# A change to a kernel

A Trainium2 kernel in Tile. Each change is traced through the code before it is run; then its result is given, and at the end why.

## The inputs

From the reference program:

~~~python
D_MODEL = 1024
BATCH = 1
SEQ = 512
DEPTH = 2
A_HEADS = 8
A_HEAD_DIM = 64
A_V_DIM = 2 * A_HEAD_DIM
A_WIDTH = A_HEADS * A_V_DIM
B_HEADS = 8
B_QK_DIM = 64
B_V_DIM = 128
B_WIDTH = B_HEADS * B_V_DIM
CONV_WIDTH = 4
CHUNK = 64
Q_BLOCK = 128
ROPE_THETA = 10000.0
EPS = 1e-6
NEG_INIT = -1e30
SPLITS = (
    A_HEADS * 2 * A_HEAD_DIM,
    A_HEADS * 2 * A_HEAD_DIM,
    A_WIDTH,
    A_WIDTH,
    2 * B_HEADS * B_QK_DIM,
    B_WIDTH,
    B_HEADS,
    B_HEADS,
    B_WIDTH,
    B_WIDTH,
    D_MODEL,
    D_MODEL,
)
D_IN = sum(SPLITS)
kernel_name = 'hybrid_diffattn_mlstm_gated_block'
_drawn_inputs = setup_inputs
def setup_inputs(seed: int = 0) -> dict:
    key = jax.random.key(seed)
    ks = jax.random.split(key, 16)
    f32 = jnp.float32
    x = jax.random.normal(ks[0], (BATCH, SEQ, D_MODEL), f32)
    offsets = jax.random.randint(ks[1], (BATCH, 1), 0, 4096, dtype=jnp.int32)
    positions = (offsets + jnp.arange(SEQ, dtype=jnp.int32)[None, :]).astype(jnp.int32)
    norm_g = 1.0 + 0.02 * jax.random.normal(ks[2], (DEPTH, D_MODEL), f32)
    w_in = jax.random.normal(ks[3], (DEPTH, D_MODEL, D_IN), f32) * D_MODEL ** -0.5
    q_norm_g = 1.0 + 0.02 * jax.random.normal(ks[4], (DEPTH, A_HEAD_DIM), f32)
    k_norm_g = 1.0 + 0.02 * jax.random.normal(ks[5], (DEPTH, A_HEAD_DIM), f32)
    lambda_qk = 0.1 * jax.random.normal(ks[6], (DEPTH, 4, A_HEAD_DIM), f32)
    attn_norm_g = 1.0 + 0.02 * jax.random.normal(ks[7], (DEPTH, A_V_DIM), f32)
    w_out_a = jax.random.normal(ks[8], (DEPTH, A_WIDTH, D_MODEL), f32) * A_WIDTH ** -0.5
    conv_w = jax.random.normal(ks[9], (DEPTH, CONV_WIDTH, 2 * B_HEADS * B_QK_DIM), f32) * CONV_WIDTH ** -0.5
    conv_b = 0.02 * jax.random.normal(ks[10], (DEPTH, 2 * B_HEADS * B_QK_DIM), f32)
    igate_b = 0.1 * jax.random.normal(ks[11], (DEPTH, B_HEADS), f32)
    fgate_b = jnp.linspace(3.0, 6.0, B_HEADS, dtype=f32)[None, :] + 0.1 * jax.random.normal(ks[12], (DEPTH, B_HEADS), f32)
    mlstm_norm_g = 1.0 + 0.02 * jax.random.normal(ks[13], (DEPTH, B_V_DIM), f32)
    w_out_b = jax.random.normal(ks[14], (DEPTH, B_WIDTH, D_MODEL), f32) * B_WIDTH ** -0.5
    w_o = jax.random.normal(ks[15], (DEPTH, D_MODEL, D_MODEL), f32) * D_MODEL ** -0.5
    return {'x': x, 'positions': positions, 'norm_g': norm_g, 'w_in': w_in, 'q_norm_g': q_norm_g,
            'k_norm_g': k_norm_g, 'lambda_qk': lambda_qk, 'attn_norm_g': attn_norm_g, 'w_out_a': w_out_a,
            'conv_w': conv_w, 'conv_b': conv_b, 'igate_b': igate_b, 'fgate_b': fgate_b,
            'mlstm_norm_g': mlstm_norm_g, 'w_out_b': w_out_b, 'w_o': w_o}
def setup_inputs(seed=0):
    import zlib
    import numpy as np
    out = dict(_drawn_inputs(seed))
    spreads = {}
    factors = {'norm_g': 3.05,
     'q_norm_g': 8.0,
     'k_norm_g': 7.38,
     'attn_norm_g': 8.0,
     'conv_b': 7.973,
     'igate_b': 64.0,
     'mlstm_norm_g': 8.0}
    for name, (base, spread) in spreads.items():
        noise = np.random.default_rng([zlib.crc32(name.encode()), seed]).standard_normal(out[name].shape)
        drawn = base * np.exp(spread * noise) if base else spread * noise
        out[name] = __import__('jax').numpy.asarray(drawn.astype(out[name].dtype))
    for name, factor in factors.items():
        out[name] = (out[name] * factor).astype(out[name].dtype)
    return out
~~~

## The kernel

This version passes the check below. Parts that the changes do not touch are left out, as marked.

~~~python
import heapq
import math
from contextlib import ExitStack
import concourse.bass as bass
import concourse.tile as tile
from concourse import mybir
from concourse._compat import with_exitstack
F32 = mybir.dt.float32
F32R = mybir.dt.float32r
I32 = mybir.dt.int32
AF = mybir.ActivationFunctionType
ALU = mybir.AluOpType
AX = mybir.AxisListType
PSUM = bass.MemoryType.PSUM
DRAM = bass.MemoryType.DRAM
P = 128
S = 512
D = 1024
NT = S // P
KT = D // P
EPS = 1e-6
NEG = -1e30
MAGIC = 12582912.0
C_ID, C_MA, C_MD, C_IF, C_SEL = 0, 128, 256, 384, 416
C_N = 424
G_AN, G_MN, G_CW, G_CB, G_FB, G_IB = 0, 1, 2, 34, 42, 43
G_N = 44
B_QK, B_LAM, B_N = 0, 128, 384
TUNE = {
# ... lines 30 to 40 left out
    "a0": 23,
    "ap": 18,
    "a4": 4,
    "ml": (1, 10, 11, 11, 13, 28),
    "ahead": 3,
# ... lines 46 to 52 left out
    "pwait": 0.2,
    "wdiff": 3673.3,
    "wsp": 3,
    "wa": (0, 0, 1, 0),
    "wb": (8, 56, 3, 1),
    "wahead": 4,
    "kact": (0, 2),
# ... lines 60 to 79 left out
def piece_keys():
    keys = []
    for c in range(4):
        keys += [("qk", c, kk) for kk in range(4)]
    for n in ("av", "bv", "wo"):
        for c in range(2):
            keys += [(n, c, kk) for kk in range(4)]
    for n in ("az", "bqk", "bo", "bz", "ga", "gb", "woa", "wob"):
        keys += [(n, m) for m in range(8)]
    return keys
KEYS = piece_keys()
KIDX = {k: i for i, k in enumerate(KEYS)}
class Recorder:
    ACT_SET = {"Exp": (0, 6), "Tanh": (0,), "Ln": (6,), "Sin": (9,)}
    SET_NAME = {0: "exp_and_others", 6: "natural_log_exp_and_others", 9: "trig_and_small"}
    def __init__(self, tc):
        self.tc, self.nc = tc, tc.nc
        self.ops = []
        self.acc = {}
        self.tiles = {}
        self.rings = {}
        self.bank = {}
        self.regions = {}
        self.pe_time = 0.0
    class Engine:
        def __init__(self, rec, name, eng):
            self._r, self._n, self._e = rec, name, eng
        def __getattr__(self, fn):
            def call(*a, **k):
                self._r.add(self._n, self._e, fn, a, k)
            return call
    def engine(self, name, eng):
        return Recorder.Engine(self, name, eng)
    def tile(self, pool, bufs, shape, dt, tag, name):
        t = pool.tile(shape, dt, tag=tag, name=name)
        self.own(t, (id(pool), tag), bufs)
        return t
    def own(self, t, ring, bufs):
        r = self.rings.setdefault(ring, {"all": [], "bufs": bufs})
        r["all"].append(t.tensor.name)
        self.tiles[t.tensor.name] = {"ring": ring, "ops": []}
    def region(self, ap):
        t = ap.tensor
        pat = tuple((st, n) for st, n in ap.ap)
        k = (tuple(t.shape), ap.offset, pat)
        if k not in self.regions:
            free = math.prod(k[0][1:])
            p0, np_ = ap.offset // free, pat[0][1]
            off = [ap.offset % free]
            for st, n in pat[1:]:
                if st in (1, -1) and n > 32:
                    off = [o + st * i for o in off for i in list(range(0, n, 32)) + [n - 1]]
                elif st:
                    off = [o + st * i for o in off for i in range(n)]
            mask = quad = 0
            for o in off:
                mask |= 1 << (o >> 5)
            for q in range(p0 // 32, (p0 + np_ - 1) // 32 + 1):
                quad |= 1 << q
            self.regions[k] = quad, mask
        return (t.name,) + self.regions[k]
    def add(self, eng, e, fn, a, k):
        i = len(self.ops)
# ... lines 143 to 183 left out
        rows = None
# ... lines 185 to 188 left out
    def cost(eng, fn, a, k):
        def cols(ap):
            n = 1
            for x in list(ap.shape)[1:]:
                n *= x
            return n
        def ps(ap):
            return isinstance(ap, bass.AP) and ap.space == PSUM
        n = cols(a[0])
# ... lines 198 to 229 left out
    def rate(o):
        src = o["a"][1]
        if o["k"].get("accum_op") is not None:
            return 150.0
        return 175.0 if src.space != DRAM or src.tensor.name.startswith("rows") else 360.0
    LAT = {("ACT", "DVE"): 131, ("ACT", "PE"): 262, ("ACT", "ACT"): 153, ("DVE", "ACT"): 130, ("DVE", "PE"): 240, ("DVE", "DVE"): 127,
           ("PE", "ACT"): 197, ("PE", "DVE"): 196, ("PE", "PE"): 0}
    def schedule(self):
# ... lines 238 to 277 left out
        free = dict.fromkeys(engs, 0.0)
        rt = [0.0] * n
        end = [0.0] * n
        dma = 0.0
# ... lines 282 to 284 left out
        def admit(i):
            for t in ops[i]["tiles"]:
                if not t["live"]:
                    r = rings[t["ring"]]
                    if not r["free"] or r["next"][-1] != t["name"]:
                        return None
            s = rt[i]
            for t in ops[i]["tiles"]:
                if not t["live"]:
                    s = max(s, min(rings[t["ring"]]["free"])[0])
            return s
        todo = [i for i in range(n) if not left[i]]
        cand = dict.fromkeys(engs)
        while len(order) < n:
# ... lines 299 to 340 left out
            if e in at_rows:
                if o["rows"] != at_rows[e]:
                    s = max(s, free[e] + 115.0)
                at_rows[e] = o["rows"]
            if e == "ACT":
                sets = self.ACT_SET.get(self.func(o))
                if sets and table not in sets:
                    s = max(s, free[e] + 1283.0)
                    table = sets[0]
                    load = table
            free[e] = s + c
            end[i] = s + c
            if o["fn"] == "dma_start":
                size = 4.0
                for x in list(o["a"][0].shape):
                    size *= x
                go = s + c if e == "POOL" else s
                dma = max(dma, go) + size / self.rate(o)
                end[i] = max(dma, go) + 2000.0
            for t in o["tiles"]:
                r = rings[t["ring"]]
                if not t["live"]:
                    t["live"] = True
                    cand = dict.fromkeys(engs)
                    m = min(r["free"])
                    r["free"].remove(m)
                    t["old"] = m[1]
                    r["next"].pop()
                    t["rel"] = 0.0
                t["left"] -= 1
                t["rel"] = max(t["rel"], end[i] + 200.0)
                if not t["left"]:
                    r["free"].append((t["rel"], t["name"]))
                    cand = dict.fromkeys(engs)
            o["load"] = load
# ... lines 376 to 382 left out
        self.end = end
        return [i for _, _, i in order]
    @staticmethod
    def func(o):
        f = [str(x) for x in o["a"] if "ActivationFunctionType" in str(type(x))]
        return f[0].split(".")[-1] if f else "Copy"
    def lat(self, a, b):
        return self.LAT.get((a["eng"], b["eng"]), 130 if a["eng"] != "POOL" else 400)
    def issue(self):
        order = self.schedule()
        self.nc.scalar.preload_act_table_set(self.SET_NAME[6])
        for i in order:
            o = self.ops[i]
            if o["load"] is not None:
                self.tc.keep_in_program_order(self.nc.scalar.preload_act_table_set(self.SET_NAME[o["load"]]))
            self.tc.keep_in_program_order(getattr(o["e"], o["fn"])(*o["a"], **o["k"]))
@with_exitstack
def kernel_body(ctx, tc, x, pos, wp, wg, cst, par, pb, ngb, out):
# ... lines 401 to 403 left out
    class Pool:
        def __init__(self, name, bufs, space=None):
            kw = {} if space is None else {"space": space}
            self.p, self.bufs, self.n = ctx.enter_context(tc.tile_pool(name=name, bufs=bufs, **kw)), bufs, name
        def tile(self, shape, dt, name, tag=None, bufs=None):
            kw = {} if bufs is None else {"bufs": bufs}
            t = self.p.tile(shape, dt, tag=tag or name, name=name, **kw)
            rec.own(t, (self.n, tag or name), bufs or self.bufs)
            return t
# ... lines 413 to 416 left out
    s5 = Pool("s5", 4)
# ... lines 418 to 422 left out
    ps_tr = Pool("ps_tr", 1, PSUM)
    ps_av = Pool("ps_av", 1, PSUM)
    dram = Pool("dram", 1, DRAM)
    V, A, T = rec.engine("DVE", nc.vector), rec.engine("ACT", nc.scalar), rec.engine("PE", nc.tensor)
    SY = rec.engine("SP", nc.sync)
    G = rec.engine("POOL", nc.gpsimd)
    def t2(name, dt=F32):
        return s2.tile([P, S], dt, tag="s2", name=name)
    def t5(shape, name, dt=F32):
        return s5.tile(shape, dt, tag="s5", name=name)
    def small(n, name, dt=F32):
        return sm.tile([P, n], dt, tag=f"sm{n}", name=name)
    def split(hi, lo, src):
        A.copy(hi, src)
        V.tensor_tensor(lo, src, hi.bitcast(F32), ALU.subtract)
    def mm3(dst, ah, al, bh, bl, first, last, **kw):
        T.matmul(dst, ah, bh, start=first, stop=False, **kw)
        T.matmul(dst, ah, bl, start=False, stop=False, **kw)
        T.matmul(dst, al, bh, start=False, stop=last, **kw)
    xcur = big.tile([P, NT, D], F32, tag="big", name="x0")
    xv = x.rearrange("(t p) d -> p t d", p=P)
    ct = cp.tile([P, C_N], F32, name="ct")
    posi = cp.tile([P, NT], I32, name="posi")
    ng0 = qkp.tile([P, D], F32, tag="q2", name="ng0")
    pt = [cp.tile([P, G_N], F32, name=f"par{l}") for l in range(depth)]
    def late_loads():
        SY.dma_start(posi, pos)
        for l in range(depth):
            SY.dma_start(pt[l], par[l])
    ident = ct[:, C_ID : C_ID + P]
    mask_a = ct[:, C_MA : C_MA + P]
    mask_d = ct[:, C_MD : C_MD + P]
    ones = cp.tile([P, P], F32R, name="ones")
    V.memset(ones.bitcast(F32), 1.0)
    epsc = cp.tile([P, 1], F32, name="epsc")
    V.memset(epsc, EPS)
    eps64 = cp.tile([P, 1], F32, name="eps64")
    V.memset(eps64, 64 * EPS)
    lneps = cp.tile([P, 1], F32, name="lneps")
    V.memset(lneps, math.log(EPS))
    zeroc = cp.tile([P, 1], F32, name="zeroc")
    V.memset(zeroc, 0.0)
    rows = dram.tile([16, S], F32, name="rows")
    if TUNE["warm"]:
        pw = ps_acc.tile([P, S], F32, tag="acc", name="warm")
# ... lines 468 to 471 left out
    cosv = cp.tile([P, NT, 32], F32, name="cosv")
    sinv = cp.tile([P, NT, 32], F32, name="sinv")
    def rope_tables():
        NF = NT * 32
        def flat(t):
            return t.rearrange("p a b -> p (a b)")
# ... lines 478 to 480 left out
        for tt in range(NT):
# ... lines 482 to 492 left out
        for _ in range(3):
# ... lines 494 to 510 left out
    def at(t, fn):
        state["n"] += 1
        heapq.heappush(due, (t, state["n"], fn))
    def defer(dt, fn):
        at(state["t"] + dt, fn)
    def run_due():
        fn = heapq.heappop(due)[2]
        if fn() is False:
            at(state["t"] + 1, fn)
    def until(done):
        n = 0
        while not done():
            run_due()
            n += 1
            assert n < 20000
    def room(n):
        return state["q2"] + n <= TUNE["slots"]
    def take(n, keep=lambda: 0):
        until(lambda: room(n + keep()))
        state["q2"] += n
    def give(n):
        state["q2"] -= n
    def q2(name):
        return qkp.tile([P, 2, S], F32R, tag="q2", name=name)
    def q2w(name, dt=F32R):
        return qkp.tile([P, D], dt, tag="q2", name=name)
    def half_zero(name, r):
        t = q2(name)
        G.memset(t[64 * (1 - r) : 64 * (2 - r)].bitcast(F32), 0.0)
        return t
    x1d = dram.tile([S, D], F32, name="x1d")
    def layer_events(l):
        lam_init = 0.8 - 0.6 * math.exp(-0.3 * l)
        par_l = pt[l]
        st = {}
        xres = x if l == 0 else x1d
        last_layer = l == depth - 1
        def layer_consts():
            pbt = t2(f"pb{l}")[:, :B_N]
            SY.dma_start(pbt, pb[l])
            ctab = cp.tile([P, NT, 2, 64], F32, tag="ctab", name=f"ctab{l}")
            stab = cp.tile([P, NT, 2, 64], F32, tag="stab", name=f"stab{l}")
            for i in range(2):
                g = pbt[:, B_QK + 64 * i : B_QK + 64 * i + 64]
                f8 = 8.0 if i else 1.0
                for hf in range(2):
                    gh = g[:, 32 * hf : 32 * hf + 32]
                    go = g[:, 32 * (1 - hf) : 32 * (1 - hf) + 32]
                    V.scalar_tensor_tensor(ctab[:, :, i, 32 * hf : 32 * hf + 32], cosv, f8, gh.unsqueeze(1).to_broadcast([P, NT, 32]), ALU.mult, ALU.mult)
                    V.scalar_tensor_tensor(
                        stab[:, :, i, 32 * hf : 32 * hf + 32], sinv, -f8 if hf == 0 else f8, go.unsqueeze(1).to_broadcast([P, NT, 32]), ALU.mult, ALU.mult
                    )
            st["ctab"], st["stab"] = ctab, stab
            lq = t2(f"lq{l}")[:, :128]
            lamv = pbt[:, B_LAM : B_LAM + 256].rearrange("p (a b d) -> p a b d", a=2, b=2)
            V.tensor_tensor(lq.rearrange("p (a d) -> p a d", a=2), lamv[:, :, 0, :], lamv[:, :, 1, :], ALU.mult)
            ld = small(2, f"ld{l}")
            V.tensor_reduce(ld, lq.rearrange("p (a d) -> p a d", a=2), AX.X, ALU.add)
            A.activation(ld, ld, AF.Exp)
            ml = cp.tile([P, 2], F32, tag=f"ml{l}", name=f"ml{l}")
            V.memset(ml[:, 0:1], 1.0)
# ... lines 572 to 574 left out
            gc = cp.tile([P, 2], F32, tag=f"gc{l}", name=f"gc{l}")
# ... lines 576 to 578 left out
        def norm_in():
            st["hh"] = big.tile([P, KT, S], F32R, tag="hh", name=f"hh{l}")
            st["hl"] = big.tile([P, KT, S], F32R, tag="hl", name=f"hl{l}")
            st["ss"] = cp.tile([P, NT], F32, tag=f"ss{l}", name=f"ss{l}")
            if l == 0:
                st["ng"] = ng0
            else:
                take(1)
                st["ng"] = q2w(f"ng{l}", F32)
                SY.dma_start(st["ng"], ngb[l])
        def norm_stat(tt):
            st[("junk", tt)] = t5([P, D], f"junk{l}_{tt}")
            A.activation(st[("junk", tt)], state["x"][tt], AF.Square, accum_out=st["ss"][:, tt : tt + 1])
        def norm_scale(tt):
            rs = st["ss"][:, tt : tt + 1]
            A.activation(rs, rs, AF.Ln, scale=1.0 / D, bias=epsc)
            A.activation(rs, rs, AF.Exp, scale=-0.5)
            for hf in range(2):
                cs = slice(hf * S, (hf + 1) * S)
                V.scalar_tensor_tensor(st[("junk", tt)][:, cs], state["x"][tt][:, cs], rs, st["ng"][:, cs], ALU.mult, ALU.mult)
            if l:
                give(1)
        def norm_back(tt):
# ... lines 602 to 604 left out
            for hf in range(2):
                pst = (ps_tr if hf == 0 else ps_av).tile([P, 4, P], F32, tag="tr" if hf == 0 else "av", name=f"ht{l}_{tt}_{hf}")
# ... lines 607 to 614 left out
        def tok_piece(key, lhs, done):
            n, c, kk = key
            def run(wh, wl):
                if kk == 0:
                    st[("acc", n, c)] = [ps_acc.tile([P, S], F32, tag="acc", name=f"{n}{l}_{c}_{t}") for t in range(NT)]
# ... lines 620 to 630 left out
        def feat_piece(key, rhs, done):
            n, m = key
            def run(wh, wl):
                acc = ps_acc.tile([P, S], F32, tag="acc", name=f"{n}{l}_{m}")
                wh3 = wh.rearrange("p (k n) -> p k n", k=KT)
                wl3 = wl.rearrange("p (k n) -> p k n", k=KT)
                for k in range(KT):
                    bh, bl = rhs(k)
                    mm3(acc, wh3[:, k, :], wl3[:, k, :], bh, bl, k == 0, k == KT - 1)
                    if k % 2 and k < KT - 1:
                        yield
                done(m, acc)
                yield
            return ("P", key, run)
        def h_tok(k, tt):
            return st["hh"][:, k, tt * P : (tt + 1) * P], st["hl"][:, k, tt * P : (tt + 1) * P]
        def h_all(k):
            return st["hh"][:, k, :], st["hl"][:, k, :]
        def o_all(k):
            until(lambda: st.get("heads") == 8)
            return st["o", k][:, 0, :], st["o", k][:, 1, :]
        CHAIN = {"P1": "X", "P6": "X", "P7": "X", "P4": "X", "P5": "Y", "P3": "Y", "P2": "Z"}
        LEFT = {"P1": "A00", "P2": "A01", "P3": "S4", "P4": "A11", "P5": "S1", "P6": "S2", "P7": "S3"}
        def seven(name, lhs, out, over):
            loc = {}
            seq = TUNE["prods"].split()
            def post(prod, t):
                X, Y, Z = (loc.get(c) for c in "XYZ")
                if prod == "P1":
                    if t == 0:
                        take(1)
                        loc["s1"] = q2w(f"s1_{name}{l}", F32)
                    A.copy(loc["s1"][:, S * t : S * t + S], X[t])
                elif prod == "P5":
# ... lines 665 to 680 left out
            def piece(prod, a):
                def run(wh, wl):
                    c = CHAIN[prod]
                    first = prod in ("P1", "P5", "P2")
                    if first and a == 0:
                        loc[c] = [ps_acc.tile([P, S], F32, tag="acc", name=f"{name}{l}_{prod}_{t}") for t in range(2)]
# ... lines 687 to 699 left out
        def u_half(op, k, t):
            ts = slice(t * P, t * P + P)
            if op == "A00":
                return tuple(x[:, st["ui"][k], ts] for x in st["uA"])
            w, o = {"A01": ("uB", 0), "A11": ("uB", 256), "S4": ("uY", 0), "S1": ("uY", 256), "S3": ("uZ", 0), "S2": ("uZ", 256)}[op]
            i = st["ui"][k]
            return tuple(x[:, i % 2, o + t * P : o + t * P + P] for x in st[w, i // 2])
        def u_over(prod):
            give({"P1": 2, "P3": 4, "P7": 4, "P4": 4}.get(prod, 0))
        def qk_done(c, tt, acc):
            if tt == 0:
                names = ("qs0", "qs1", "ks0", "ks1")
                if c % 2 == 0:
                    until(lambda: c == 0 or st.get(("A", 1), 0) > 5)
                    xt = big.tile([P, 8, S], F32R, tag="big", name=f"qk{l}_{c}x")
# ... lines 715 to 720 left out
                st[("rq", c)] = cp.tile([P, NT, 8], F32, tag=f"rq{c % 2}", name=f"rq{l}_{c}")
# ... lines 722 to 725 left out
            if tt in TUNE["qsq"]:
                for i in range(8):
                    A.activation(sq[:, 64 * i : 64 * i + 64], acc[:, 64 * i : 64 * i + 64], AF.Square, accum_out=ss[:, i : i + 1])
            else:
                A.activation(sq, acc, AF.Square)
                V.tensor_reduce(ss, sq.rearrange("p (g d) -> p g d", d=64), AX.X, ALU.add)
            rq = t2(f"rot{l}_{c}_{tt}")
            r2 = sq
            a4 = acc.rearrange("p (i g d) -> p i g d", i=2, g=4)
            q4 = rq.rearrange("p (i g d) -> p i g d", i=2, g=4)
            s4 = r2.rearrange("p (i g d) -> p i g d", i=2, g=4)
            ctab, stab = st["ctab"], st["stab"]
            V.tensor_tensor(q4, a4, ctab[:, tt].unsqueeze(2).to_broadcast([P, 2, 4, 64]), ALU.mult)
            for hf in range(2):
                o = 32 * hf
                V.tensor_tensor(
                    s4[:, :, :, o : o + 32],
                    a4[:, :, :, 32 - o : 64 - o],
                    stab[:, tt, :, o : o + 32].unsqueeze(2).to_broadcast([P, 2, 4, 32]),
                    ALU.mult,
                )
            V.tensor_tensor(rq, rq, r2, ALU.add)
            st[("rot", tt % 2)] = rq
            if tt % 2 == 0:
                return
            both = st["qss"]
            rqv = st[("rq", c)][:, tt - 1 : tt + 1, :].rearrange("p a b -> p (a b)")
            y = small(16, f"qy{l}_{c}_{tt}")
            A.activation(y, both, AF.Ln, bias=eps64)
            A.activation(y, y, AF.Exp, scale=-0.5)
            t = small(16, f"qt{l}_{c}_{tt}")
            V.tensor_tensor(t, y, y, ALU.mult)
# ... lines 758 to 760 left out
            for t in (tt - 1, tt):
                qk_back(c, t, st[("rot", t % 2)])
        def qk_back(c, tt, rq):
            k3 = rq[:, 256:512].rearrange("p (g d) -> p g d", d=64)
            rk = st[("rq", c)][:, tt, 4:8].unsqueeze(2).to_broadcast([P, 4, 64])
            if tt in TUNE["kact"]:
                for g in range(4):
                    A.activation(k3[:, g, :], k3[:, g, :], AF.Copy, scale=st[("rq", c)][:, tt, 4 + g : 5 + g])
            else:
                V.tensor_tensor(k3, k3, rk, ALU.mult)
            def back():
                pst = ps_tr.tile([P, 4, P], F32, tag="tr", name=f"qkt{l}_{c}_{tt}")
                for g in range(4):
                    T.transpose(pst[:, g, :], rq[:, g * P : (g + 1) * P], ident)
                ts = slice(tt * P, (tt + 1) * P)
                q0, q1, k0, k1 = (t[:, :, ts] for t in st[("qs", c)])
                kl0, kl1 = (t[:, :, ts] for t in st[("kl", c)])
                L, H = slice(0, 64), slice(64, 128)
                for q, k, kl, a, b in ((q0, k0, kl0, L, H), (q1, k1, kl1, H, L)):
                    A.copy(q[a], pst[a, 0:2, :])
                    V.tensor_tensor(q[b], pst[a, 0:2, :], q[a].bitcast(F32), ALU.subtract)
                    A.copy(k[a], pst[a, 2:4, :])
                    A.copy(k[b], pst[a, 2:4, :])
                    V.tensor_tensor(kl[a], pst[a, 2:4, :], k[a].bitcast(F32), ALU.subtract)
                st[("qkn", c)] = tt + 1
            defer(TUNE["qkt"], back)
        def v_done(tag):
            def f(c, tt, acc):
                take(1)
                v = q2(f"{tag}{l}_{c}_{tt}")
                st[(tag, c, tt)] = v
                split(v[:, 0, :], v[:, 1, :], acc)
            return f
        def silu2(dst, acc, name):
            t = t2(name)
            A.activation(t, acc, AF.Tanh, scale=0.5)
            V.scalar_tensor_tensor(dst, t, 1.0, acc, ALU.add, ALU.mult)
        def az_done(m, acc):
            if m > 1:
                until(lambda: st.get(("A", m - 2), 0) > 9)
            g = gp.tile([P, S], F32, tag="gate", name=f"saz{l}_{m}")
            silu2(g, acc, f"taz{l}_{m}")
            st[("az", m)] = g
        def bo_done(m, acc):
            until(lambda: st.get(("A", 6 + m), 0) > 9 if m < 2 else st.get(("M", m - 2), 0) > 5)
            g = gp.tile([P, S], F32, tag="gate", name=f"sbo{l}_{m}")
            A.activation(g, acc, AF.Tanh, scale=0.5)
            st[("bg", m)] = g
        def bz_done(m, acc):
            z = t2(f"sbz{l}_{m}")
            silu2(z, acc, f"tbz{l}_{m}")
            g = st[("bg", m)]
            V.scalar_tensor_tensor(g, g, 1.0, z, ALU.add, ALU.mult)
            st[("bgd", m)] = True
        def ga_done(m, acc):
            if "ua" not in st:
                until(lambda: st.get(("A", 5), 0) > 5)
                st["ua"] = big.tile([P, 8, S], F32, tag="big", name=f"ua{l}")
            A.activation(st["ua"][:, m, :], acc, AF.Tanh, scale=0.5)
            st[("ua", m)] = st["ua"][:, m, :]
        def woa_done(m, acc):
            st["nwoa"] = st.get("nwoa", 0) + 1
            if st["nwoa"] == 8:
                give(8)
            ua = st[("ua", m)]
            V.scalar_tensor_tensor(ua, ua, 1.0, acc, ALU.add, ALU.mult)
        def gb_done(m, acc):
            if m < 2:
                until(lambda: st.get(("M", 6 + m), 0) > 5)
            g = gp.tile([P, S], F32, tag="gate", name=f"sgb{l}_{m}")
            A.activation(g, acc, AF.Tanh, scale=0.5)
            st[("gb", m)] = g
        def wob_done(m, acc):
            n = st["nu"] = st.get("nu", -1) + 1
            g, u = st[("gb", m)], st["ua"][:, m, :]
            V.scalar_tensor_tensor(g, g, 1.0, acc, ALU.add, ALU.mult)
            V.tensor_tensor(u, g, u, ALU.add)
            st["ud", m] = True
            if st.get(("ud", (m + 4) % 8)):
                st.setdefault("up", []).append(m % 4)
            if n == 7:
                give(8)
            while len(st.get("up", [])) > len(st.get("ui", {})) and (n == 7 or len(st.get("ui", {})) < 2):
                u_forms(st["up"][len(st.setdefault("ui", {}))])
        def u_forms(k):
# ... lines 846 to 854 left out
            L, H = slice(0, 256), slice(256, S)
# ... lines 856 to 887 left out
        def bqk_done(m, acc):
# ... lines 889 to 898 left out
            L, H = slice(0, 64), slice(64, 128)
            n = 2 * grp + pl
            def keep():
                return 0 if st.get("nwoa", 0) else 8 - st.get("heads", 0)
# ... lines 903 to 918 left out
        def gate_piece():
            def run(wh, wl):
                acc = ps_acc.tile([P, S], F32, tag="acc", name=f"gt{l}")
                w3 = wh.rearrange("p (k n) -> p k n", k=KT)
                for k in range(KT):
                    bh, bl = h_all(k)
                    T.matmul(acc, w3[:, k, :], bh, start=k == 0, stop=False)
                    T.matmul(acc, w3[:, k, :], bl, start=False, stop=k == KT - 1)
                    if k % 2 and k < KT - 1:
                        yield
                gates(acc)
                yield
            return ("P", "gate", run)
        def gates(acc):
            R = slice(0, 8)
# ... lines 934 to 939 left out
            def logsig():
                pst = ps_tr.tile([P, NT * 8], F32, tag="tr", name=f"gft{l}")
# ... lines 942 to 958 left out
                def rest():
                    lf = ps_tr.tile([P, S], F32, tag="tr", name=f"glf{l}")[R]
# ... lines 961 to 974 left out
                    def back():
                        pst = ps_tr.tile([P, NT, 8], F32, tag="tr", name=f"gct{l}")
                        for i in range(NT):
                            T.transpose(pst[:, i, :], iv[:, i * P : (i + 1) * P], ident[0:8, 0:8])
                        gcol = cp.tile([P, NT, 8], F32, tag="gcol", name=f"gcol{l}")
                        A.copy(gcol, pst)
                        st["gcol"] = gcol
# ... lines 982 to 986 left out
            def step(i):
                def f():
                    prev = st.get((name[0], name[1] - 1), len(fns))
                    if pos[0] != i or not need(i) or (i == 0 and name[1] and prev < TUNE["gate" + name[0]]):
                        return False
                    fns[i]()
                    pos[0] = i + 1
                    st[name] = i + 1
                return f
            for i, dt in enumerate(offs):
                at(t0 + dt, step(i))
        OFF = (0, 512, 1024, 896)
        def attn_head(h, t0):
            c, hl, g = h // 2, h % 2, h // 4
            loc = {}
            def qk(j):
                n = P * (j + 1)
                sc = ps_sc.tile([P, 2, S], F32, tag="sc", name=f"sc{l}_{h}_{j}")
                qs = slice(j * P, (j + 1) * P)
                q, k, kl = st[("qs", c)][0:2], st[("qs", c)][2:4], st[("kl", c)]
                for r in range(2):
                    T.matmul(sc[:, r, :n], q[r][:, hl, qs], k[r][:, hl, :n], start=True, stop=False)
                    T.matmul(sc[:, r, :n], q[r][:, hl, qs], kl[r][:, hl, :n], start=False, stop=True)
                if j == 3 and hl:
                    give(2 if c % 2 == 0 else 6)
                dg = sc[:, :, n - P : n]
                V.tensor_tensor(dg, dg, mask_a.unsqueeze(1).to_broadcast([P, 2, P]), ALU.add)
                mx = small(2, f"mx{l}_{h}_{j}")
                V.tensor_reduce(mx, sc[:, :, :n], AX.X, ALU.max)
                rq = st[("rq", c)][:, j, 2 * hl : 2 * hl + 2]
                V.scalar_tensor_tensor(mx, mx, -1.0, rq, ALU.mult, ALU.mult)
                p = t5([P, 2, S], f"p{l}_{h}_{j}")
                sums = small(2, f"sums{l}_{h}_{j}")
                for r in range(2):
                    A.activation(p[:, r, :n], sc[:, r, :n], AF.Exp, bias=mx[:, r : r + 1], scale=rq[:, r : r + 1], accum_out=sums[:, r : r + 1])
                V.reciprocal(sums, sums)
                V.tensor_tensor(sums, sums, st["ml"], ALU.mult)
                if j in TUNE["actp"]:
                    A.activation(p[:, 1, :n], p[:, 1, :n], AF.Copy, scale=sums[:, 1:2])
                else:
                    V.tensor_scalar(p[:, 1, :n], p[:, 1, :n], sums[:, 1:2], None, ALU.mult)
                V.scalar_tensor_tensor(p[:, 0, :n], p[:, 0, :n], sums[:, 0:1], p[:, 1, :n], ALU.mult, ALU.add)
                loc["p", j] = p
            def tr(j):
                if j == 0:
                    loc["uh"] = t5([P, 1280], f"uh{l}_{h}", F32R)
                    loc["ul"] = t5([P, 1280], f"ul{l}_{h}", F32R)
                pst = ps_tr.tile([P, 4, P], F32, tag="tr", name=f"ut{l}_{h}_{j}")
                for k in range(j + 1):
                    T.transpose(pst[:, k, :], loc["p", j][:, 0, k * P : (k + 1) * P], ident)
                uh, ul = (loc[n].rearrange("p (b c) -> p b c", c=P) for n in ("uh", "ul"))
                bs = slice(j, j + 3 * min(j, 2) + 1, 3)
                split(uh[:, bs, :], ul[:, bs, :], pst[:, : min(j, 2) + 1, :])
                if j == 3:
                    split(uh[:, 7, :], ul[:, 7, :], pst[:, 3, :])
            def av():
                loc["av"] = o = ps_av.tile([P, S], F32, tag="av", name=f"av{l}_{h}")
# ... lines 1044 to 1055 left out
            def fin():
                take(1)
                st["o", h] = q2(f"oa{l}_{h}")
                o = loc["av"]
                r = ms_back(loc["ms"], f"a{l}_{h}", None)
                V.scalar_tensor_tensor(r, o, st["gc"][:, 0:1], r, ALU.mult, ALU.mult)
                V.tensor_tensor(r, r, st[("az", h)], ALU.mult)
                split(st["o", h][:, 0, :], st["o", h][:, 1, :], r)
                st["heads"] = h + 1
            def msq():
                loc["ms"] = ms_front(loc["av"], f"a{l}_{h}", h in TUNE["foldA"])
# ... lines 1067 to 1069 left out
            def need(i):
                if i in (0, 1, 3, 5) and st.get(("qkn", c), 0) < (1, 2, 0, 3, 0, 4)[i]:
                    return False
                if i == 8 and (("av", g, 3) not in st or st.get(("A", h - 1), 10) < 10):
                    return False
                return not (i == 9 and (("az", h) not in st or not room(1)))
            chain(("A", h), t0, o, fns, need)
        def fold(a, name):
            L, H = slice(0, 64), slice(64, 128)
            b = t2(f"fb_{name}")[L]
            yield b
            hl = t2(f"fo_{name}", F32R)
            V.tensor_tensor(a[L], a[L], b, ALU.add)
            A.copy(hl[L], a[L])
            V.tensor_tensor(hl[H], a[L], hl[L].bitcast(F32), ALU.subtract)
            yield [hl]
        def hi_lo(a, name):
            sh, sl = t2(f"msh_{name}", F32R), t2(f"msl_{name}", F32R)
            split(sh, sl, a)
            return [sh, sl]
        def psum_over(dst, parts):
            for i, t in enumerate(parts):
                T.matmul(dst, ones, t, start=i == 0, stop=i == len(parts) - 1)
        def ms_front(o, name, folded):
            sq = t2(f"ms_{name}")
            if not folded:
                A.activation(sq, o, AF.Square)
                return sq, hi_lo(sq, name)
            f = fold(sq, name)
            A.activation(sq[0:64], o[0:64], AF.Square)
            A.activation(next(f), o[64:128], AF.Square)
            return sq, next(f)
        def ms_back(parts, name, add):
            sq, parts = parts
            ms = ps_tr.tile([P, S], F32, tag="tr", name=f"msp_{name}")
            psum_over(ms, parts)
            if add is None:
                A.activation(sq, ms, AF.Ln, scale=1.0 / P, bias=epsc)
            else:
                V.scalar_tensor_tensor(sq, ms, 1.0 / P, add, ALU.mult, ALU.add)
                A.activation(sq, sq, AF.Ln)
            A.activation(sq, sq, AF.Exp, scale=-0.5)
            return sq
        def ml_head(h, t0):
            grp, pl = h // 4, (h % 4) // 2
            loc = {}
            def decay():
                dd = t5([P, 1280], f"dd{l}_{h}")
                for i in range(NT):
                    n = S - P * i
                    SY.dma_start(dd[:, OFF[i] : OFF[i] + n], rows[h : h + 1, P * i :].to_broadcast([P, n]))
                for o in (0, 896):
                    n = 1024 if o == 0 else 256
                    dg = dd[:, o : o + n].rearrange("p (a b) -> p a b", a=2)[:, :, 0:P]
                    V.tensor_tensor(dg, dg, mask_d.unsqueeze(1).to_broadcast([P, 2, P]), ALU.add)
                for i in range(NT):
                    seg = dd[:, OFF[i] : OFF[i] + S - P * i]
                    A.activation(seg, seg, AF.Exp, bias=st["gcol"][:, i, h : h + 1])
                loc["dd"] = dd
            def expm():
                em = t2(f"em{l}_{h}")
                SY.dma_start(em, rows[8 + h : 9 + h, :].to_broadcast([P, S]))
                loc["em"] = em
            def sT(dst, i):
                q, k, ql = st[("mq", h // 2)], st[("mk", h // 2)], st[("mql", grp)]
                ks = slice(P * i, P * (i + 1))
                T.matmul(dst, k[:, h % 2, ks], q[:, h % 2, P * i :], start=True, stop=False)
                T.matmul(dst, k[:, h % 2, ks], ql[h % 2][:, pl, P * i :], start=False, stop=True)
            def scores():
                dd = loc["dd"]
                sc = ps_sc.tile([P, 2, S], F32, tag="sc", name=f"ms{l}_{h}")
                sT(sc[:, 0, :], 0)
                sT(sc[:, 1, 0:384], 1)
                sT(sc[:, 1, 384:512], 3)
                V.scalar_tensor_tensor(dd[:, 0:1024], sc.rearrange("p a b -> p (a b)"), 2.0**-5, dd[:, 0:1024], ALU.mult, ALU.mult)
            def scores2():
                dd = loc["dd"]
                sc = ps_sc.tile([P, 2, S], F32, tag="sc", name=f"ms2{l}_{h}")
# ... lines 1148 to 1157 left out
            def num():
                o = ps_av.tile([P, S], F32, tag="av", name=f"num{l}_{h}")
                loc["num"] = o
                den = ps_tr.tile([P, S], F32, tag="tr", name=f"den{l}_{h}")
# ... lines 1162 to 1188 left out
            def fin():
                take(1)
                st["o", h] = q2(f"ob{l}_{h}")
                o = loc["num"]
                assert ("bgd", h) in st
                r = ms_back(loc["ms"], f"b{l}_{h}", loc["dq"])
                V.scalar_tensor_tensor(r, o, st["gc"][:, 1:2], r, ALU.mult, ALU.mult)
                V.tensor_tensor(r, r, st[("bg", h)], ALU.mult)
                split(st["o", h][:, 0, :], st["o", h][:, 1, :], r)
                st["heads"] = h + 1
            def need(i):
                if i == 0 and "gcol" not in st:
                    return False
                if i == 2 and (("mq", h // 2) not in st or ("mk", h // 2) not in st):
                    return False
                if i == 4 and (("bv", grp, 3) not in st or st.get(("M", h - 1), 6) < 6 or st[("A", 7)] < 10):
                    return False
                if i == 5 and st.get("nwoa", 0) < 8:
                    return False
                return not (i == 5 and (("bgd", h) not in st or not room(1)))
            chain(("M", h), t0, TUNE["ml"], [decay, expm, scores, scores2, num, fin], need)
        def tok(n, c, lhs, done):
            return [tok_piece((n, c, kk), lhs, done) for kk in range(4)]
        def fp(n, m, rhs, done):
            return feat_piece((n, m), rhs, done)
        ps = {}
        for c in range(4):
            ps["qk%d" % c] = tok("qk", c, h_tok, qk_done)
        for c in range(2):
            ps["av%d" % c] = tok("av", c, h_tok, v_done("av"))
            ps["bv%d" % c] = tok("bv", c, h_tok, v_done("bv"))
        ps["wo"] = seven("wo", u_half, wo_out, u_over)
        for n, rhs, done in (("az", h_all, az_done), ("ga", h_all, ga_done), ("gb", h_all, gb_done), ("bo", h_all, bo_done), ("bz", h_all, bz_done),
                             ("bqk", h_all, bqk_done), ("woa", o_all, woa_done), ("wob", o_all, wob_done)):
            for m in range(8):
                ps["%s%d" % (n, m)] = [fp(n, m, rhs, done)]
        ps["gate"] = [gate_piece()]
        out_p = []
        for n in TUNE["order"].split():
            out_p += ps.pop(n)
        assert not ps, ps.keys()
        def norm(tt):
            if tt == 0:
                norm_in()
            norm_stat(tt)
            norm_scale(tt)
            norm_back(tt)
        def begin(t0):
            if l == 0:
                for tt in range(NT):
                    norm(tt)
            if l == 0:
                at(t0 + TUNE["lc"], lambda: (rope_tables(), layer_consts()))
            else:
                at(t0 + TUNE["lc"], layer_consts)
            for h in range(8):
                attn_head(h, t0 + TUNE["a0"] + TUNE["ap"] * h + (TUNE["a4"] if h > 3 else 0))
            for h in range(8):
                ml_head(h, t0 + TUNE["m0"] + TUNE["mp"] * h + (TUNE["m4"] if h > 3 else 0))
# ... lines 1248 to 1257 left out
    def source(l, n, kh, c, a):
        return wp[l, KIDX[n, c, 2 * kh + a]]
# ... lines 1260 to 1274 left out
    def way(i):
        key = pieces[i][1]
        if key == "gate" or key[0] == "seven" and key[2] not in ("P1", "P2", "P3"):
            return "s"
        for w in "ab":
            lo, hi, step, ph = TUNE["w" + w]
            if lo <= i % per < hi and i % step in ((ph,) if isinstance(ph, int) else ph):
                return w
        return "s"
    def wtile(name, dt):
        tag = name.rstrip("0123456789")
        return wpool.tile([P, 1024], dt, tag=tag, bufs=2 if tag == "wr" else 3, name=name)
    def src_of(i):
        l, key = pieces[i]
        if key == "gate":
            return wg[l]
        if key[0] == "seven":
            _, n, prod, a = key
            return source(l, n, *{"P1": (0, 0), "P2": (1, 0), "P3": (1, 1)}[prod], a)
        return wp[l, KIDX[key]]
# ... lines 1295 to 1314 left out
    def load_sums(i):
        if i < len(pieces) and pieces[i][1][0] == "seven" and pieces[i][1][2] in ("P5", "P7") and ("sum", i) not in loaded:
            l, (_, n, prod, a) = pieces[i]
            add_up(l, n, {"P5": "T1", "P7": "T3"}[prod], a)
            loaded["sum", i] = True
# ... lines 1320 to 1374 left out
        for _ in run(*ready[i]):
# ... lines 1376 to 1436 left out
_ORDER = ["x", "pos", "wp", "wg", "cst", "par", "pb", "ngb"]
def kernel(**inputs):
# ... lines 1439 to 1444 left out
    for name in _ORDER:
        a = laid[name]
        arrays[f"in_{name}_dram"] = a
        args.append(nc.dram_tensor(f"in_{name}_dram", a.shape, mybir.dt.from_np(a.dtype), kind="ExternalInput").ap())
    args.append(nc.dram_tensor("out_0_dram", (S, D), F32, kind="ExternalOutput").ap())
# ... lines 1450 to 1454 left out
~~~

## The check

Each version is built for the chip and then run in the instruction-level simulator with its race detector on. The run must end, and the outputs must be finite and agree with the reference within bounds. A version can fail by a data race, a semaphore race, a deadlock, NaN or inf, wrong values, a read of memory that it has not written, or a refusal by the build. The simulator fills memory that was never written with NaN and refuses most reads of bytes that still belong to an earlier tile. Tile gives a tile its slot at its first write; tiles of one tag take their slots in the order in which the code first writes them, while other ready work may be reordered; a deadlock over slots is found when the kernel is built.

## Change 1, to the kernel above

~~~diff
--- before.py
+++ after.py
@@ -53,6 +53,7 @@
     "pwait": 0.2,
     "wdiff": 3673.3,
     "wsp": 3,
+    "qq": 2,
     "wa": (0, 0, 1, 0),
     "wb": (8, 56, 3, 1),
     "wahead": 4,
@@ -356,7 +357,7 @@
                     size *= x
                 go = s + c if e == "POOL" else s
                 dma = max(dma, go) + size / self.rate(o)
-                end[i] = max(dma, go) + 2000.0
+                end[i] = max(dma, go) + (4000.0 if o["a"][1].tensor.name.startswith("rows") else 2500.0)
             for t in o["tiles"]:
                 r = rings[t["ring"]]
                 if not t["live"]:
@@ -439,6 +440,7 @@
         T.matmul(dst, ah, bh, start=first, stop=False, **kw)
         T.matmul(dst, ah, bl, start=False, stop=False, **kw)
         T.matmul(dst, al, bh, start=False, stop=last, **kw)
+    QW, QR = (SY, SY) if TUNE["qq"] == 0 else (G, SY) if TUNE["qq"] == 1 else (G, G)
     xcur = big.tile([P, NT, D], F32, tag="big", name="x0")
     xv = x.rearrange("(t p) d -> p t d", p=P)
     ct = cp.tile([P, C_N], F32, name="ct")
@@ -446,7 +448,8 @@
     ng0 = qkp.tile([P, D], F32, tag="q2", name="ng0")
     pt = [cp.tile([P, G_N], F32, name=f"par{l}") for l in range(depth)]
     def late_loads():
-        SY.dma_start(posi, pos)
+        for c in range(NT):
+            SY.dma_start(posi[32 * c : 32 * c + 32, :], pos.rearrange("(d t) c -> c d t", t=NT)[c])
         for l in range(depth):
             SY.dma_start(pt[l], par[l])
     ident = ct[:, C_ID : C_ID + P]
@@ -552,7 +555,7 @@
             stab = cp.tile([P, NT, 2, 64], F32, tag="stab", name=f"stab{l}")
             for i in range(2):
                 g = pbt[:, B_QK + 64 * i : B_QK + 64 * i + 64]
-                f8 = 8.0 if i else 1.0
+                f8 = 8.0 if i else -1.0
                 for hf in range(2):
                     gh = g[:, 32 * hf : 32 * hf + 32]
                     go = g[:, 32 * (1 - hf) : 32 * (1 - hf) + 32]
@@ -644,6 +647,8 @@
             return ("P", key, run)
         def h_tok(k, tt):
             return st["hh"][:, k, tt * P : (tt + 1) * P], st["hl"][:, k, tt * P : (tt + 1) * P]
+        def h_perm(k, tt):
+            return st["hh"][:, k, tt::NT], st["hl"][:, k, tt::NT]
         def h_all(k):
             return st["hh"][:, k, :], st["hl"][:, k, :]
         def o_all(k):
@@ -736,14 +741,9 @@
             s4 = r2.rearrange("p (i g d) -> p i g d", i=2, g=4)
             ctab, stab = st["ctab"], st["stab"]
             V.tensor_tensor(q4, a4, ctab[:, tt].unsqueeze(2).to_broadcast([P, 2, 4, 64]), ALU.mult)
-            for hf in range(2):
-                o = 32 * hf
-                V.tensor_tensor(
-                    s4[:, :, :, o : o + 32],
-                    a4[:, :, :, 32 - o : 64 - o],
-                    stab[:, tt, :, o : o + 32].unsqueeze(2).to_broadcast([P, 2, 4, 32]),
-                    ALU.mult,
-                )
+            a5, s5_ = (x.rearrange("p (i g h d) -> p i g h d", i=2, g=4, h=2) for x in (acc, r2))
+            stb = stab[:, tt].rearrange("p i (h d) -> p i h d", h=2).unsqueeze(2).to_broadcast([P, 2, 4, 2, 32])
+            V.tensor_tensor(s5_, a5[:, :, :, ::-1, :], stb, ALU.mult)
             V.tensor_tensor(rq, rq, r2, ALU.add)
             st[("rot", tt % 2)] = rq
             if tt % 2 == 0:
@@ -761,28 +761,43 @@
             for t in (tt - 1, tt):
                 qk_back(c, t, st[("rot", t % 2)])
         def qk_back(c, tt, rq):
-            k3 = rq[:, 256:512].rearrange("p (g d) -> p g d", d=64)
-            rk = st[("rq", c)][:, tt, 4:8].unsqueeze(2).to_broadcast([P, 4, 64])
+            r8 = rq.rearrange("p (g d) -> p g d", d=64)
             if tt in TUNE["kact"]:
-                for g in range(4):
-                    A.activation(k3[:, g, :], k3[:, g, :], AF.Copy, scale=st[("rq", c)][:, tt, 4 + g : 5 + g])
+                for g in range(8):
+                    A.activation(r8[:, g, :], r8[:, g, :], AF.Copy, scale=st[("rq", c)][:, tt, g : g + 1])
             else:
-                V.tensor_tensor(k3, k3, rk, ALU.mult)
+                V.tensor_tensor(r8, r8, st[("rq", c)][:, tt, 0:8].unsqueeze(2).to_broadcast([P, 8, 64]), ALU.mult)
+            if tt == 0:
+                take(2)
+                st["tr"] = [q2w(f"tr{i}{l}_{c}", F32) for i in range(2)]
+            for i in range(2):
+                V.transpose(st["tr"][i].rearrange("p (a r) -> p a r", r=P)[:, :, tt::NT], rq[:, 256 * i : 256 * i + 256])
+            if tt < NT - 1:
+                return
+            scr = dram.tile([S, S], F32, name=f"scr{l}_{c}")
+            for i in range(2):
+                for b in range(NT):
+                    QW.dma_start(
+                        scr[256 * i : 256 * i + 256, P * b : P * b + P].rearrange("(a b) r -> b a r", b=32),
+                        st["tr"][i][32 * b : 32 * b + 32].rearrange("p (a r) -> p a r", r=P),
+                    )
+            give(2)
             def back():
-                pst = ps_tr.tile([P, 4, P], F32, tag="tr", name=f"qkt{l}_{c}_{tt}")
-                for g in range(4):
-                    T.transpose(pst[:, g, :], rq[:, g * P : (g + 1) * P], ident)
-                ts = slice(tt * P, (tt + 1) * P)
-                q0, q1, k0, k1 = (t[:, :, ts] for t in st[("qs", c)])
-                kl0, kl1 = (t[:, :, ts] for t in st[("kl", c)])
                 L, H = slice(0, 64), slice(64, 128)
-                for q, k, kl, a, b in ((q0, k0, kl0, L, H), (q1, k1, kl1, H, L)):
-                    A.copy(q[a], pst[a, 0:2, :])
-                    V.tensor_tensor(q[b], pst[a, 0:2, :], q[a].bitcast(F32), ALU.subtract)
-                    A.copy(k[a], pst[a, 2:4, :])
-                    A.copy(k[b], pst[a, 2:4, :])
-                    V.tensor_tensor(kl[a], pst[a, 2:4, :], k[a].bitcast(F32), ALU.subtract)
-                st[("qkn", c)] = tt + 1
+                s5 = scr.rearrange("(i g e f) t -> i e f g t", i=2, g=2, e=2)
+                (q0, q1, k0, k1), (kl0, kl1) = st[("qs", c)], st[("kl", c)]
+                take(2)
+                for e, q, k, kl, a, b in ((0, q0, k0, kl0, L, H), (1, q1, k1, kl1, H, L)):
+                    r = q2w(f"re{e}{l}_{c}", F32).rearrange("p (g t) -> p g t", g=2)
+                    QR.dma_start(r[a], s5[0, e])
+                    G.dma_start(q[a], s5[0, e])
+                    QR.dma_start(r[b], s5[1, e])
+                    G.dma_start(k[a], s5[1, e])
+                    G.dma_start(k[b], s5[1, e])
+                    V.tensor_tensor(q[b], r[a], q[a].bitcast(F32), ALU.subtract)
+                    V.tensor_tensor(kl[a], r[b], k[b].bitcast(F32), ALU.subtract)
+                give(2)
+                st[("qkn", c)] = NT
             defer(TUNE["qkt"], back)
         def v_done(tag):
             def f(c, tt, acc):
@@ -1010,15 +1025,13 @@
                 if j == 3 and hl:
                     give(2 if c % 2 == 0 else 6)
                 dg = sc[:, :, n - P : n]
-                V.tensor_tensor(dg, dg, mask_a.unsqueeze(1).to_broadcast([P, 2, P]), ALU.add)
+                V.tensor_tensor(dg, dg, mask_a.unsqueeze(1).to_broadcast([P, 2, P]), ALU.subtract)
                 mx = small(2, f"mx{l}_{h}_{j}")
-                V.tensor_reduce(mx, sc[:, :, :n], AX.X, ALU.max)
-                rq = st[("rq", c)][:, j, 2 * hl : 2 * hl + 2]
-                V.scalar_tensor_tensor(mx, mx, -1.0, rq, ALU.mult, ALU.mult)
+                V.tensor_reduce(mx, sc[:, :, :n], AX.X, ALU.min)
                 p = t5([P, 2, S], f"p{l}_{h}_{j}")
                 sums = small(2, f"sums{l}_{h}_{j}")
                 for r in range(2):
-                    A.activation(p[:, r, :n], sc[:, r, :n], AF.Exp, bias=mx[:, r : r + 1], scale=rq[:, r : r + 1], accum_out=sums[:, r : r + 1])
+                    A.activation(p[:, r, :n], sc[:, r, :n], AF.Exp, bias=mx[:, r : r + 1], scale=-1.0, accum_out=sums[:, r : r + 1])
                 V.reciprocal(sums, sums)
                 V.tensor_tensor(sums, sums, st["ml"], ALU.mult)
                 if j in TUNE["actp"]:
@@ -1117,7 +1130,7 @@
                 dd = t5([P, 1280], f"dd{l}_{h}")
                 for i in range(NT):
                     n = S - P * i
-                    SY.dma_start(dd[:, OFF[i] : OFF[i] + n], rows[h : h + 1, P * i :].to_broadcast([P, n]))
+                    G.dma_start(dd[:, OFF[i] : OFF[i] + n], rows[h : h + 1, P * i :].to_broadcast([P, n]))
                 for o in (0, 896):
                     n = 1024 if o == 0 else 256
                     dg = dd[:, o : o + n].rearrange("p (a b) -> p a b", a=2)[:, :, 0:P]
@@ -1128,7 +1141,7 @@
                 loc["dd"] = dd
             def expm():
                 em = t2(f"em{l}_{h}")
-                SY.dma_start(em, rows[8 + h : 9 + h, :].to_broadcast([P, S]))
+                G.dma_start(em, rows[8 + h : 9 + h, :].to_broadcast([P, S]))
                 loc["em"] = em
             def sT(dst, i):
                 q, k, ql = st[("mq", h // 2)], st[("mk", h // 2)], st[("mql", grp)]
@@ -1213,7 +1226,7 @@
             return feat_piece((n, m), rhs, done)
         ps = {}
         for c in range(4):
-            ps["qk%d" % c] = tok("qk", c, h_tok, qk_done)
+            ps["qk%d" % c] = tok("qk", c, h_perm, qk_done)
         for c in range(2):
             ps["av%d" % c] = tok("av", c, h_tok, v_done("av"))
             ps["bv%d" % c] = tok("bv", c, h_tok, v_done("bv"))
~~~

### Trace

1. The diff, in order.
   - `"qq": 2` is new, and it makes `QW, QR = (G, G)`.
   - `end[i]` changes only the scheduler's DMA estimate.
   - `posi` is loaded in four 32-partition parts.
   - `f8` becomes -1 for q.
   - `h_perm` takes tokens `tt::NT` and is used by the qk pieces.
   - The two-half RoPE product becomes one op with a reversed axis.
   - `qk_back` scales q and k, transposes on VectorE into two `q2`-tag tiles, writes a DRAM tile `scr` and reads it back into q, k and `re` tiles.
   - Attention subtracts the mask, takes a min and uses scale -1.
   - `decay` and `expm` loads move to G.

2. Do the positions follow the permuted tokens? With `hh[:, k, tt::NT]`, output partition p holds token tt + 4p. The load gives `posi[32c+d, t]` = `pos[4d+t, c]`. The layout code is left out; with pos as [P, NT], token = 128c + p, this is token 128c+4d+t = t + 4(32c+d). It matches for c=0, d=0, t=0 (token 0) and for c=3, d=31, t=3 (token 511).

3. Does the sign flip hold? q's `ctab` and `stab` both carry f8 = -1, so q is negated and scores are -q·k. Subtracting a mask of about -1e30 gives +1e30 on masked entries, and the min is minus the true maximum. `Exp(-sc + mx)` is then exp(score - max). The per-row q scale formerly in `scale=rq` is now applied in `qk_back` over all eight groups. The algebra is unchanged.

4. RoPE operands: `a5[:, :, :, ::-1, :]` swaps the 32-wide halves, and `stb` has the order i, g, h, d. Output column h=0 takes the input half at 32, as before. The Trainium skill describes tensor_tensor's layout as three 3-D patterns. Four free dims are written, but i and g merge in the accumulator (256 = 4·64), and h and d merge in `stb`, leaving three each. Whether the builder merges them is not printed, so a small risk remains.

5. The transpose. The skill says VectorE transposes 32×32 blocks independently. So `tr[32b+x, a, tt+4y]` = `rq[32b+y, 32a+x]`. Partition 32b+y is token 128b+4y+tt, so the column r = tt+4y in block b is in natural order. After tt = 0..3 all 128 values of r are filled. The write puts this at `scr[256i+32a+x, 128b+r]`, which is feature-major and token-ordered. Correct.

6. The reads. `s5[i, e]` has shape [64, 2, 512] over f, g, t, which matches `q[a]`. For e=0, a=L: q[L] is the rounded high part, q[H] = r[L] - q[L], k goes to both halves, and kl[L] = r[H] - k[H]. Both inputs of each subtraction start in the same quadrant. The float32 to float32r copies are casts, and the skill allows a cast only from GpSimd; they are issued on G. Legal.

7. Slots. `tr` takes two and gives them back once its DMAs are recorded; `re` does the same. Both have 4 KiB per partition, like other `q2` tiles. Whether `TUNE["slots"]` leaves room, and the size of `s2`, are not printed; nothing on the page shows a cycle.

8. Is the order of `scr` writes before reads kept? Tile sees the order in which `issue` emits, and `issue` emits what `schedule` chose, not the recorded order. That order is drawn from dependencies, and the printed piece is `region`. It was made for a tensor whose partitions come from the first dim: `p0, np_ = ap.offset // free, pat[0][1]`, later dims going into `mask` by `o >> 5`.

9. Numbers for `scr`, free = 512. The write with i=0, b=0 has pattern [512,32], [16384,8], [1,128] and offset 0. So p0=0, np_=32, quad bit 0, and mask bits 512a + 0..3. For b=3 the mask is 512a + 12..15, with quad bit 0 again. For i=1, offset 131072, p0=256, quad bit 8.

10. The read `s5[0, 0]` has offset 0, pattern [512,64], [65536,2], [1,512]: quad bits 0, 1; mask bits 0..15 and 2048..2063. It shares quad 0 and the bits of a=0 and a=4 with every b. It is seen to depend on all four writes.

11. The read `s5[0, 1]` has offset 64·512 = 32768, so p0=64 and quad bits 2, 3. The writes of i=0 carry quad bit 0 only, since the step of 32 rows went into the mask. Nothing is shared. Yet the true rows 64..127 and 192..255 are written by a=2,3,6,7 of those same DMAs. For i=1, the read has p0=320, quad bits 10, 11, against the writes' bit 8. Again nothing shared.

12. Does another line hold these e=1 reads back? `r` for e=1 is `re1`, in the `q2` ring; `admit` requires ring order, so it follows `re0`'s first write, which waits for the i=0 writes. That holds `r[a]` in place. `r[b]` becomes admissible after that, but the i=1 writes need not be out. `G.dma_start(q[a], s5[0, 1])`, `k[a]` and `k[b]` write the q1 and k1 halves of an older tile, with no `re` operand. Their ring gate is the tile's slot, not `scr`. `scr` itself has its own ring of one slot, free from the start, so a read can make it live.

13. Would they be moved? `todo` starts with every op with no dependency left, and candidates are compared by start time. The G writes wait for the tt=3 transposes, scaling and the qk matmuls. The e=1 reads have no such predecessor, so G can start them while the writes are not ready. Issued first, they read a DRAM tile nobody has written. Tile then takes that as program order, so it makes the later writes wait for the reads, not the reverse. The bodies of `add` and part of `schedule`, which could treat DRAM specially or weigh recorded order, are left out.

14. Remaining places. `rows` reads on G have a pattern starting [0,128], so their quads cover the writers' quad 0. `qkn` jumps to 4, which meets every threshold in `need`. The layer-1 norm order before `h_perm` reads is in left-out lines.

15. Weighing. The arithmetic, permutation and dtypes close. The open fault is the recorder's map of `scr`: reads for e=1 share no quadrant bit with their writers, so nothing printed orders them. The expected first failure is a read of never-written `scr` bytes; wrong data or NaN would only follow from it. The unseen dependency code leaves a fair chance that the order survives.

Verdict before the run: it reads memory that it has not written, or goes out of bounds (chance of passing: 45 in 100).

### Result

The version produced NaN or inf.

~~~text
NonfiniteError: scr0_0_178 has 65536 nan elements, 100%
~~~

## Trying a fix

Steps 8 to 13 found this fault. The 65536 elements, 100%, of `scr0_0_178` match one whole `s5[i, e]` read, 64 x 2 x 512, where a write covers only 256 x 128 elements. `region` must count row-stepping later dims as rows.

~~~diff
--- before.py
+++ after.py
@@ -128,6 +128,9 @@
             p0, np_ = ap.offset // free, pat[0][1]
             off = [ap.offset % free]
+            starts = [p0]
             for st, n in pat[1:]:
-                if st in (1, -1) and n > 32:
+                if free > 1 and n > 1 and st and st % free == 0:
+                    starts = [r + st // free * i for r in starts for i in range(n)]
+                elif st in (1, -1) and n > 32:
                     off = [o + st * i for o in off for i in list(range(0, n, 32)) + [n - 1]]
                 elif st:
@@ -136,6 +139,7 @@
             for o in off:
                 mask |= 1 << (o >> 5)
-            for q in range(p0 // 32, (p0 + np_ - 1) // 32 + 1):
-                quad |= 1 << q
+            for r in starts:
+                for q in range(r // 32, (r + np_ - 1) // 32 + 1):
+                    quad |= 1 << q
             self.regions[k] = quad, mask
         return (t.name,) + self.regions[k]
~~~

Each `scr` write now carries quad bits 0 to 7 or 8 to 15 and its own column bits, while the reads with e=1 carry 2, 3, 6, 7 or 10, 11, 14, 15 and all columns. Each read therefore meets its four writers and follows them. SBUF views keep their masks. Risks are the left-out `add`, which may treat high quad bits otherwise, and faults hidden by the NaN, such as float32r rounding or slot pressure from the new order. Chance of passing: 77 in 100.

The patched version passed the check.

The NaN is gone, so the order of writes and reads of `scr` was the fault. The patch cures it: each write now overlaps all reads of its own half. Nothing of the change is given up. `region` still counts the first dim as adjacent rows; the `pos` view steps four rows there, harmless while it is only read. The run shows that the left-out `add` accepts the high bits. The patched version was not run on a chip.

## Why change 1 failed

The rule comes from the code: `issue` emits what `schedule` returns, so an order that the recorder's map misses can be lost before Tile sees the instructions. Tile then takes the emitted order as the program's order. For a tensor that is both written and read, the map has to name at least the rows that an access really touches.

In the kernel before the change, `rows` was safe, because its 16 rows all lie in quad 0. A chip would execute the same early read and compute on stale DRAM bytes; this was not run.

The trace in hindsight. The forecast of failure and its cause were right, but not the class of report: the verdict named a read of unwritten memory, and step 15 put NaN only after it, while the check reported NaN. Step 11 decided it: its quad bits recount correctly, as do the masks of steps 9 and 10. Step 13's event, a read of `scr` before its bytes are written, is what the message shows.

Step 12 is false in "re0's first write, which waits for the i=0 writes": `r[b]` of `re0` reads `s5[1, 0]`, waits only for the i=1 writes and may make `re0` live first. So `r[a]` of `re1` is not surely held.

The doubt in step 13 about `add` and `schedule` is settled: nothing there restored the order, and correct bits in `region` were enough. The patched version keeps the reversed-axis operand and the slot use, so the doubts of steps 4 and 7 close. Step 2 rested on the left-out layout.

To carry over. When a hand-written dependency map decides issue order and a change adds accesses to a DRAM tile whose patterns step rows in a later dim, or by more than one row in the first, compute the map's bits for each writer and reader pair and compare them with the rows truly touched.
